# A change to a kernel

A Trainium2 kernel in raw Bass. Each change is traced through the code before it is run; then its result is given, and at the end why.

## The inputs

From the reference program:

~~~python
D_MODEL = 1024
BATCH = 1
SEQ = 1024
DEPTH = 1
GRID_W = 64
CTX_LEN = 256
EPS = 1e-6
CONV_CH = 256
CONV_WIDTH = 31
GDN_HEADS = 4
GDN_DK = 64
GDN_DV = 64
GDN_WIDTH = GDN_HEADS * GDN_DV
GDN_QKV = 2 * GDN_HEADS * GDN_DK + GDN_WIDTH
SHORT_CONV = 5
GDN_CHUNK = 64
HEAD_DIM = 64
ATTN_Q_HEADS = 8
ATTN_KV_HEADS = 2
ATTN_GROUP = ATTN_Q_HEADS // ATTN_KV_HEADS
ATTN_WIDTH = ATTN_Q_HEADS * HEAD_DIM
Q_BLOCK = 128
ROPE_THETA = 10000.0
MIX_WIDTH = CONV_CH + GDN_WIDTH + ATTN_WIDTH
N_GROUPS = 4
EXPERTS_PER_GROUP = 8
N_EXPERTS = N_GROUPS * EXPERTS_PER_GROUP
TOP_K = 2
D_EXPERT = 512
MOE_BLOCK = 128
IN_SIZES = (GDN_QKV, 2 * GDN_HEADS, 2 * GDN_HEADS,
            ATTN_KV_HEADS * HEAD_DIM, ATTN_KV_HEADS * HEAD_DIM,
            CONV_CH, CONV_CH, GDN_WIDTH, ATTN_WIDTH)
CTX_STATE_COLS = GDN_QKV + 4 * GDN_HEADS + 2 * ATTN_KV_HEADS * HEAD_DIM
D_IN = CTX_STATE_COLS + 2 * CONV_CH + GDN_WIDTH + ATTN_WIDTH
kernel_name = "hybrid_conv_deltanet_gqa_hmoe_dit"
~~~

The reference program's inputs, by name, type and shape:

~~~text
x: float32 [1, 1024, 1024]
c: float32 [1, 1024]
ctx: float32 [1, 256, 1024]
c_ctx: float32 [1024]
mod_w: float32 [1, 1024, 6144]
mod_b: float32 [1, 6144]
norm1_g: float32 [1, 1024]
norm2_g: float32 [1, 1024]
w_in: float32 [1, 1024, 2320]
conv_dw_w: float32 [1, 31, 256]
conv_dw_b: float32 [1, 256]
conv_ln_g: float32 [1, 256]
conv_ln_b: float32 [1, 256]
conv_pw_w: float32 [1, 256, 256]
conv_pw_b: float32 [1, 256]
gdn_conv_w: float32 [1, 5, 768]
gdn_a_log: float32 [1, 2, 4]
gdn_dt_bias: float32 [1, 2, 4]
gdn_norm_g: float32 [1, 64]
attn_q_norm_g: float32 [1, 64]
attn_k_norm_g: float32 [1, 64]
w_out: float32 [1, 1024, 1024]
router_group_w: float32 [1, 1024, 4]
router_group_b: float32 [1, 4]
router_expert_w: float32 [1, 1024, 32]
router_expert_b: float32 [1, 32]
expert_w_gate: float32 [1, 32, 1024, 512]
expert_w_up: float32 [1, 32, 1024, 512]
expert_w_down: float32 [1, 32, 512, 1024]
final_norm_g: float32 [1024]
~~~

## The kernel

This version passes the check below. Parts that the changes do not touch are left out, as marked.

~~~python
from contextlib import ExitStack
import concourse.bass as bass
from concourse import mybir
F32 = mybir.dt.float32
F32R = mybir.dt.float32r
I32 = mybir.dt.int32
U32 = mybir.dt.uint32
ALU = mybir.AluOpType
ACT = mybir.ActivationFunctionType
AX = mybir.AxisListType
P = 128
D = 1024
KT = D // P
L, LC = 1024, 256
NT, NCT = L // P, LC // P
TA = NT + NCT
TOK = L + LC
EPS = 1e-6
NH, HD = 4, 64
# ... lines 20 to 45 left out
    same = p // 64 == f // 64
    earlier = p < f
# ... lines 48 to 53 left out
    row = np.repeat(np.arange(L // 64), 64).astype(np.float32)
# ... lines 55 to 66 left out
def trunk(nc, x, c, ctx_in, c_ctx, mod_w, mod_b, norm1_g, norm2_g, w_in,
# ... lines 68 to 72 left out
    with ctx:
# ... lines 74 to 85 left out
        psum = ctx.enter_context(nc.psum_tensor("psum", [P, 8, 512], F32))
        def at(kb, *dims, dt=F32):
            n = 1
            for d in dims:
                n *= d
            o = int(kb * 256)
            v = arena[:, o:o + n] if o < CUT else small[:, o - CUT:o - CUT + n]
            if dt != F32:
                v = v.bitcast(dt)
            if len(dims) == 2:
                v = v.rearrange("p (a b) -> p a b", a=dims[0])
            elif len(dims) == 3:
                v = v.rearrange("p (a b c) -> p a b c", a=dims[0], b=dims[1])
            elif len(dims) == 4:
                v = v.rearrange("p (a b c d) -> p a b c d", a=dims[0], b=dims[1], c=dims[2])
            return v
# ... lines 102 to 179 left out
        s2_kt, s2_ktv, s2_ktl, s2_zo, s2_zk, s2_zero, s2_idr = (
            sem("s2_" + n) for n in ("kt", "ktv", "ktl", "zo", "zk", "zero", "idr"))
# ... lines 182 to 220 left out
        def evac_jobs(eng, me, n0, n1):
            for n in range(n0, n1):
# ... lines 223 to 228 left out
                if kind == "xT":
                    a0, na = GROUPS[i]
                    dst, src = hT[:, j, a0 * P:(a0 + na) * P], b[:, 0:na * P]
                    if e == "A":
                        nc.scalar.activation(dst, src, ACT.Copy).then_inc(done, 1)
# ... lines 234 to 250 left out
                elif kind == "kv":
                    nc.scalar.activation(ab[:, i, :], b[:, 0:16], ACT.Copy)
# ... lines 253 to 261 left out
                if e == "A":
                    nc.scalar.activation(dst, src, ACT.Copy).then_inc(done, 1)
# ... lines 264 to 333 left out
        def queries(act, n):
# ... lines 335 to 337 left out
            nc.scalar.activation(qT2[n % 4], psum[:, MISC, :], ACT.Copy).then_inc(s2_qt, 1)
# ... lines 339 to 363 left out
        def row_out(act, n):
# ... lines 365 to 367 left out
            nc.scalar.activation(qTm[n % 4], psum[:, MISC, :], ACT.Copy).then_inc(s2_rowv, 1)
# ... lines 369 to 371 left out
        def _(sp):
# ... lines 373 to 387 left out
            def x_in(a):
                src = ctx_in[0, a * P:(a + 1) * P, :] if a < NCT else x[0, (a - NCT) * P:(a - NCT + 1) * P, :]
# ... lines 390 to 471 left out
        def _(act):
# ... lines 473 to 494 left out
            for j in range(2, 4):
                last = nc.scalar.activation(modrow[0:2, j * 512:(j + 1) * 512], psum[32 * j:32 * j + 2, 0, :], ACT.Copy)
# ... lines 497 to 509 left out
            nc.scalar.activation(idr, ident, ACT.Copy).then_inc(s2_idr, 1)
            act.wait_ge(s_ssk, 1)
            nc.scalar.activation(ssh[:, 64:84], ssh[:, 64:84], ACT.Sqrt, bias=eps_h[:, 0:1], scale=1.0 / HD).then_inc(s_stdk, 1)
            def keys_out(g0):
                for g in range(g0, g0 + 3):
# ... lines 515 to 517 left out
                    nc.scalar.activation(kTh[:, v, o:o + w], psum[:, g % 3, 0:w], ACT.Copy).then_inc(s2_ktv, 1)
# ... lines 519 to 543 left out
        def _(dve):
# ... lines 545 to 652 left out
            nc.vector.tensor_copy(kn[:, 0:NCT], ksrc[:, 0:NCT])
            for t in range(NT):
                sn = ropet[:, t, 64:128].rearrange("p (a b c) -> p a b c", a=2, b=2)
                for hf in range(2):
                    nc.vector.tensor_tensor(rotated(ktmp[:, t])[:, :, :, hf, :], rotated(ksrc[:, NCT + t])[:, :, :, 1 - hf, :],
                                            sn[:, :, hf, :].unsqueeze(1).broadcast_to([P, KVH, 2, 16]), ALU.mult)
                last = nc.vector.tensor_tensor(kn[:, NCT + t], ksrc[:, NCT + t],
                                               ropet[:, t, 0:64].unsqueeze(1).broadcast_to([P, KVH, HD]), ALU.mult)
            link(last)
            link(nc.vector.tensor_tensor(kn[:, NCT:], kn[:, NCT:], ktmp[:, 0:NT], ALU.add))
# ... lines 663 to 693 left out
        def _(pe):
# ... lines 695 to 748 left out
            for n, (kind, i, j, e) in enumerate(jobs):
                if kind != "xT":
# ... lines 751 to 761 left out
                    for k in range(KT):
# ... lines 763 to 777 left out
                        else:
                            c0, m = (0, 256) if kind == "z" else (256, 512)
                            a = NCT + i
# ... lines 781 to 804 left out
                if n in (J_Q + 2, J_Q + 3):
# ... lines 806 to 808 left out
                    for g in range(3 * (n - J_Q - 2), 3 * (n - J_Q - 2) + 3):
# ... lines 810 to 812 left out
                        for i_ in range(KCH[ch][1] // P):
                            for r in (slice(0, 64), slice(64, 128)):
# ... lines 815 to 862 left out
        def _(dve):
# ... lines 864 to 873 left out
            def inverse(p, half_):
# ... lines 875 to 878 left out
                c_ = slice(256 * half_, 256 * half_ + 256)
# ... lines 880 to 903 left out
        def _(act):
# ... lines 905 to 915 left out
            def raw_out(p):
                hh, m = divmod(p, QH // 2)
                act.wait_ge(s2_pv, KTL * (p + 1))
                nc.scalar.activation(attnT[:, m, hh * 512:(hh + 1) * 512], psum[:, 7, :], ACT.Copy).then_inc(s2_ev, 1)
# ... lines 920 to 944 left out
        def _(pe):
            def scores(p, j, b):
# ... lines 947 to 953 left out
                keys = slice(j * P, (j + 1) * P)
# ... lines 955 to 981 left out
                for k in range(2):
                    last = nc.tensor.matmul(psum[:, MISC, :], wpw[:, k, m * P:(m + 1) * P],
                                            cacc[:, k, hh * 512:(hh + 1) * 512], start=k == 0, stop=k == 1)
                last.then_inc(s2_pwm, 1)
            def for_next(p, i):
                scores_for_max(pe, heads_of(p + 1)[i // 4], i % 4)
            pe.wait_ge(s2_pw, 16)
            for p in range(PAIRS):
                more = p + 1 < PAIRS
                for jj in range(KTL // 2):
                    scores(p, 2 * jj, 0)
                    scores(p, 2 * jj + 1, 0)
                    if more:
                        if jj == 0:
                            turn(pe, heads_of(p + 1)[0])
                        else:
                            for_next(p, (0, 2, 4, 7)[jj - 1])
                    scores(p, 2 * jj, 1)
                    scores(p, 2 * jj + 1, 1)
                    if p and jj == 1:
                        denominators(p - 1)
                    if more and jj == 3:
                        for_next(p, 5)
                    if p < 4 and jj == 4:
                        pointwise(p)
                    if jj:
                        values(p, 2 * jj - 2)
                        values(p, 2 * jj - 1)
                    elif p:
                        values(p - 1, KTL - 2)
                        values(p - 1, KTL - 1)
                    if more:
                        if jj == 0:
                            turn(pe, heads_of(p + 1)[1])
                        elif jj < 4:
                            for_next(p, (1, 3, 6)[jj - 1])
                        if jj == 3:
                            if p:
                                pe.wait_ge(s2_rec, 2 * p)
                            max_row(pe, 2 * p + 2)
                        if jj == 4:
                            if p < 4:
                                pe.wait_ge(s2_out, p + 1)
                            max_row(pe, 2 * p + 3)
            values(PAIRS - 1, KTL - 2)
            values(PAIRS - 1, KTL - 1)
            denominators(PAIRS - 1)
        middle.close()
        retire_semaphores()
        tok = at(41, TA, 3, NH, HD)
        u_all = at(71, TA, 2, NH, HD)
        wT_all = at(91, TA, NH, P)
        qgT_all = at(115, NT, NH, P)
        pT_all = at(0, NT, 2, NH * HD)
        zs = at(141, NT, 256)
        XT_all, Ln_all, X_all = at(71, TA, 8, HD), at(91, TA, 8, HD), at(111, TA, 8, HD)
        m_inc, m_low, m_16 = at(16, 2, HD), at(16.5, HD), at(16.75, HD)
        sqt = at(131, 2, 512)
        gU, decay = (at(131, 2, NH, HD), at(171, 2, NH, HD)), at(133, 2, 8, HD)
        kb, tmp = at(149, 8, HD), at(151, 1024)
        kqT, kbT = at(155, 2, 4, P), at(159, 2, 4, P)
        dlow, dinc = at(163, 2, 8, HD), at(167, 2, 8, HD)
        M_, WT_ = at(171, 2, 8, HD), at(175, 2, 8, HD)
        kvb = at(179, 2, NH, P)
        qg = at(183, NH, 2, HD)
        sysL = at(185, TA // 2, 16, 16)
        sysX, sysXT = (at(179, 4, 16, 16), at(138, 1, 16, 16)), (at(175, 4, 16, 16), at(137, 1, 16, 16))
        m_pre = at(187, 2, P)
        onesf, m_same = at(140, P), at(140.5, P)
        arow, dtrow = at(193, 8), at(193.03125, 8)
        gnr = at(193.0625, HD)
        AB = TA * 16
        o = 194.75
        gx, gy, gz = at(o + .625, TA, 2, NH), at(o + .9375, TA, 2, NH), at(o + 1.25, TA, 2, NH)
        beta, bexp = at(o + 1.5625, TA, 2, NH), at(o + 1.875, TA, 2, NH)
        gam, egam, ekd = at(o + 2.1875, TA, 2, NH), at(o + 2.5, TA, 2, NH), at(o + 2.8125, TA, 2, NH)
        glb = at(o + 3.125, 2, TA, NH)
        ssn = at(o + 3.4375, TA * 8)
        oss = at(o + 4.0625, NT * NH)
        e2 = at(o + 4.1875, 2)
# ... lines 1062 to 1068 stand in the diff
        gdnT = at(57, 2, L)
        low_h = nc.dram_tensor("low_blocks", (TA, P, 512), F32)
        inv_h = nc.dram_tensor("inverse_blocks", (2, 8, TA, 8 * 256), F32)
        low_dram, inv_dram = low_h.ap(), inv_h.ap()
        EARLY_K = (0, 1, 4, 5, 6, 7)
        early_mix = [convT[:, 0], convT[:, 1]] + [attnT[:, k] for k in range(4)]
        early_w = ([at(kb, 512) for kb in (201, 203, 205, 190.5, 127, 129)],
                   [at(kb, 512) for kb in (155, 157, 159, 161, 149, 163)])
        EARLY1 = 5
        EARLY = [(t, 0) for t in range(NT)] + [(t, 1) for t in range(EARLY1)]
        NE0 = 5
        NEK = len(EARLY_K)
        EARLY_BANK = (6, 7, 7, 7, 7, 0, 1, 6, 7, 0, 1, 6, 7)
        early_dram = nc.dram_tensor("early_out", (2, L, 512), F32).ap()
        def early_y(e):
            return at(123 + 2 * (e % 2), 512) if e < NE0 else at((167, 133)[e % 2], 512)
        def early_rows_of(e):
            t, hh = EARLY[e]
            return early_dram[hh, t * P:(t + 1) * P, :]
        third = ExitStack()
        b3 = third.enter_context(nc.Block())
        def sems(names):
            return (sem("s3_" + n) for n in names.split())
        s3_cst, s3_row, s3_one, s3_unit, s3_clear = sems("cst row one unit clear")
        s3_tr, s3_tra, s3_trd = sems("tr tra trd")
        s3_v, s3_a = sems("v a")
        s3_x, s3_sig, s3_abs, s3_g, s3_sq, s3_ssn, s3_stdn, s3_norm = sems("x sig abs g sq ssn stdn norm")
        s3_pre, s3_prev, s3_gl, s3_eg = sems("pre prev gl eg")
        s3_kb, s3_kq, s3_kqv, s3_gU, s3_gb, s3_E, s3_abd, s3_D = sems("kb kq kqv gU gb E abd D")
        s3_dlow, s3_dinc, s3_G, s3_Q, s3_L, s3_PT = sems("dlow dinc G Q L PT")
        s3_low = [sem("s3_low0"), sem("s3_low1")]
        s3_sys, s3_base, s3_back, s3_inv = ([sem(f"s3_{n}{g}") for g in range(2)] for n in ("sys", "base", "back", "inv"))
        s3_M, s3_WT, s3_WTv, s3_RT, s3_RX, s3_XT, s3_X = sems("M WT WTv RT RX XT X")
        s3_R32, s3_T0, s3_T1 = sems("R32 T0 T1")
        s3_ew0, s3_ew1, s3_ep, s3_ey = sems("ew0 ew1 ep ey")
        s3_esp, s3_est = ([sem(f"s3_{n}{i}") for i in range(2)] for n in ("esp", "est"))
        s3_kvb, s3_qg, s3_qgt, s3_w, s3_u, s3_wv, s3_uv, s3_qgv = sems("kvb qg qgt w u wv uv qgv")
        SLOTS = ((0, 4), (4, 1))
        LAST_TILE = (8, TA)
        def lat(t):
            return t >= NCT
        def group(t):
            return 0 if t < LAST_TILE[0] else 1
        def half(c_):
            return slice(64 * c_, 64 * c_ + 64)
        def heads(v):
            return v.unsqueeze(2).broadcast_to([v.shape[0], NH, HD])
        def wide(v):
            return v.rearrange("p d h -> p (d h)").unsqueeze(2).broadcast_to([P, 8, HD])
        def both(v):
            return v.unsqueeze(1).broadcast_to([P, 2, NH, HD])
        def parity(v, hp):
            return v.rearrange("p (d a b) n -> p d a b n", d=2, b=2)[:, :, :, hp, :]
        def bank(b):
            return psum[:, b, :].rearrange("p (a n) -> p a n", n=HD)
        def inverse_back(eng, g, n):
            s0, ns = SLOTS[g]
            for s in range(ns):
                for half_ in range(2):
                    t = 2 * (s0 + s) + half_
                    eng.dma_start(inv_dram[n, :, t], (sysXT, sysX)[n][g][64 * half_:64 * half_ + 64, s]).then_inc(s3_back[g], 16)
        def inverse_in(eng, g, n):
            s0, ns = SLOTS[g]
            v = (XT_all, X_all)[n]
            for m in range(8):
                rows = bass.AP(inv_h, ((n * 8 + m) * TA + 2 * s0) * 8 * 256, [[16, 16], [256, 16 * ns], [1, 16]])
                j = m % 4 * 16
                eng.dma_start(v[16 * m:16 * m + 16, 2 * s0:2 * s0 + 2 * ns, :, j:j + 16].rearrange("p t a j -> p (t a) j"),
                              rows).then_inc(s3_inv[g], 16)
        @b3.sync
        def _(sp):
            sp.dma_start(arow, drow(gdn_a_log)).then_inc(s3_row, 16)
            sp.dma_start(dtrow, drow(gdn_dt_bias)).then_inc(s3_row, 16)
            sp.dma_start(gnr, drow(gdn_norm_g)).then_inc(s3_row, 16)
            for w, k in zip(early_w[0], EARLY_K):
                sp.dma_start(w, w_out[0, k * P:(k + 1) * P, 0:512]).then_inc(s3_ew0, 16)
            sp.dma_start(m_pre, cst[:, M_PRE * P:(M_PRE + 2) * P].rearrange("p (a n) -> p a n", a=2)).then_inc(s3_cst, 16)
            sp.dma_start(m_same, cst[:, M_SAME * P:(M_SAME + 1) * P]).then_inc(s3_cst, 16)
            sp.dma_start(at(16, 4 * HD), cst[:, M_NARROW:M_NARROW + 4 * HD]).then_inc(s3_cst, 16)
            def collect(t):
# ... lines 1149 to 1187 left out
        def _(pool):
# ... lines 1189 to 1205 left out
            def masked_decay(t):
# ... lines 1207 to 1211 left out
                if lat(t):
                    if lat(t - 2):
                        pool.wait_ge(s3_PT, t - 1 - NCT)
# ... lines 1215 to 1238 left out
            def products(t):
# ... lines 1240 to 1247 left out
                if lat(t):
                    if t > NCT:
                        pool.wait_ge(s3_qgt, t - NCT)
# ... lines 1251 to 1276 left out
        def _(act):
# ... lines 1278 to 1281 left out
            def tokens(t):
                act.wait_ge(s3_tr, 2 * t + 1)
                nc.scalar.activation(tok[:, t, 0:2].rearrange("p a h d -> p (a h d)"), psum[:, 2 * t % 4, :], ACT.Copy
# ... lines 1285 to 1302 left out
            def transposed(t):
                act.wait_ge(s3_kq, t + 1)
                if t >= 2:
                    act.wait_ge(s3_G, t - 1)
                    if lat(t - 2):
                        act.wait_ge(s3_Q, t - 1 - NCT)
                na = 4 if lat(t) else 2
                nc.scalar.activation(kqT[:, t % 2, 0:na], psum[:, 0, 0:na * P].rearrange("p (a n) -> p a n", a=na), ACT.Copy)
                nc.scalar.activation(kbT[:, t % 2], psum[:, 1, :].rearrange("p (a n) -> p a n", a=4), ACT.Copy
# ... lines 1312 to 1317 left out
            def early_sums(e):
# ... lines 1319 to 1322 left out
                nc.scalar.activation(early_y(e), psum[:, EARLY_BANK[e], :], ACT.Copy).then_inc(s3_ey, 1)
# ... lines 1324 to 1336 left out
            for t in range(1, TA):
# ... lines 1338 to 1341 left out
                if t <= 5:
                    zeros = ident[:, 0:HD].unsqueeze(1).unsqueeze(1).broadcast_to([P, 2, 8, HD])
                    nc.scalar.activation(XT_all[:, 2 * t - 2:2 * t], zeros, ACT.Copy, scale=0.0).then_inc(s3_clear, 1)
# ... lines 1345 to 1363 left out
            def merged(t, level):
                act.wait_ge(s3_WT, 2 * t + 1 + level)
                for c_ in range(2):
                    last = nc.scalar.activation(WT_[half(c_), t % 2], bank(4 * (t % 2) + c_)[half(c_)], ACT.Copy)
                last.then_inc(s3_WTv, 1)
            def corner(t):
                act.wait_ge(s3_R32, t + 1)
                for c_ in range(2):
                    r = slice(64 * c_ + 32, 64 * c_ + 64)
                    last = nc.scalar.activation(X_all[r, t, 4:8, 0:32], bank(4 * (t % 2) + 2 + c_)[r, 4:8, 0:32], ACT.Copy)
                last.then_inc(s3_T1, 1)
            def outputs(t):
                act.wait_ge(s3_w, t + 1)
                if lat(t):
                    act.wait_ge(s3_qgt, t + 1 - NCT)
                b0 = 4 * (t % 2)
                for c_ in range(2):
                    last = nc.scalar.activation(wT_all[:, t, :, half(c_)], bank(b0 + c_)[:, 0:4], ACT.Copy)
                last.then_inc(s3_wv, 1)
                if lat(t):
                    act.wait_ge(s3_u, t + 1)
                    for i in range(2):
                        last = nc.scalar.activation(qgT_all[:, t - NCT, 2 * i:2 * i + 2],
                                                    psum[:, b0 + i, 256:512].rearrange("p (h n) -> p h n", h=2), ACT.Copy)
# ... lines 1388 to 1396 left out
        def _(dve):
# ... lines 1398 to 1441 left out
            def spans(t):
                dve.wait_ge(s3_gb, t + 1)
                if t >= 2:
                    dve.wait_ge(s3_dlow, t - 1)
                    if lat(t - 2):
                        dve.wait_ge(s3_dinc, t - 1 - NCT)
# ... lines 1448 to 1460 left out
            def scores(t):
                dve.wait_ge(s3_Q, t + 1 - NCT)
                dve.wait_ge(s3_dinc, t + 1 - NCT)
                for hp in range(2):
                    last = nc.vector.tensor_tensor(
                        parity(pT_all[:, t - NCT].rearrange("p d (h n) -> p (d h) n", n=HD), hp),
# ... lines 1467 to 1514 left out
            def corner(t):
                dve.wait_ge(s3_R32, t + 1)
                for c_ in range(2):
                    r = slice(64 * c_, 64 * c_ + 32)
# ... lines 1519 to 1535 left out
        def _(pe):
# ... lines 1537 to 1610 left out
            def gram(t):
# ... lines 1612 to 1627 left out
                if t == NCT:
                    pe.wait_ge(s3_gl, 4)
                    pe.wait_ge(s3_prev, 2)
                else:
                    pe.wait_ge(s3_PT, t - NCT)
# ... lines 1633 to 1660 left out
            def first(t):
# ... lines 1662 to 1667 left out
                if t == 1:
                    pe.wait_ge(s3_ey, len(EARLY))
                    pe.wait_ge(s3_PT, NT)
                    pe.wait_ge(s3_E, TA)
                if t >= 2:
                    pe.wait_ge(s3_wv, t - 1)
                    if lat(t - 2):
                        pe.wait_ge(s3_qgv, t - 1 - NCT)
                blocks(b0, t, M_[:, t % 2], XT_all[:, t]).then_inc(s3_WT, 1)
            def second(t):
                b0 = 4 * (t % 2)
                pe.wait_ge(s3_WTv, 2 * t + 1)
                if t >= 2:
                    pe.wait_ge(s3_uv, t - 1)
                blocks(b0, t, X_all[:, t], WT_[:, t % 2]).then_inc(s3_RT, 1)
                blocks(b0 + 2, t, WT_[:, t % 2], X_all[:, t]).then_inc(s3_RX, 1)
            def third_(t):
                pe.wait_ge(s3_XT, t + 1)
                blocks(4 * (t % 2), t, Ln_all[:, t], XT_all[:, t]).then_inc(s3_WT, 1)
            def fourth_(t):
                b0 = 4 * (t % 2)
                pe.wait_ge(s3_WTv, 2 * t + 2)
                pe.wait_ge(s3_X, t + 1)
                blocks(b0 + 2, t, X_all[:, t], WT_[:, t % 2], range(4))
                blocks(b0 + 2, t, WT_[:, t % 2], X_all[:, t], range(4, 8)).then_inc(s3_R32, 1)
            def outputs(t):
                b0 = 4 * (t % 2)
                pe.wait_ge(s3_T0, t + 1)
                pe.wait_ge(s3_T1, t + 1)
                pe.wait_ge(s3_kvb, t + 1)
                def inverse_t(d, h, r):
                    return XT_all[r, t, h] if d == 0 else X_all[r, t, 4 + h]
                for d in range(2):
                    for h in range(NH):
                        for c_ in range(2):
                            r = half(c_)
                            last = nc.tensor.matmul(psum[half(d), b0 + c_, h * HD:(h + 1) * HD], kvb[r, d, h, 0:64],
                                                    inverse_t(d, h, r), start=True, stop=True)
                last.then_inc(s3_w, 1)
                if lat(t):
                    pe.wait_ge(s3_qg, t + 1 - NCT)
                    for h in range(NH):
                        o = 256 + h % 2 * P
                        last = nc.tensor.transpose(psum[:, b0 + h // 2, o:o + P], qg[:, h].rearrange("p d n -> p (d n)"), ident)
                    last.then_inc(s3_qgt, 1)
                for d in range(2):
                    for h in range(NH):
                        for c_ in range(2):
                            r = half(c_)
                            a = 4 * d + h
                            last = nc.tensor.matmul(psum[r, b0 + 2 + c_, a * HD:(a + 1) * HD], inverse_t(d, h, r),
                                                    kvb[r, d, h, 64:128], start=True, stop=True)
                last.then_inc(s3_u, 1)
            first(0)
            second(0)
            for t in range(TA):
                third_(t)
                if t + 1 < TA:
                    first(t + 1)
                fourth_(t)
                if t + 1 < TA:
                    second(t + 1)
                outputs(t)
        third.close()
        retire_semaphores()
        STEPS = 2 * TA
        wo_kb = (133, 137, 149, 153, 173, 177, 181, 189)
        wo = [at(kb, D) for kb in wo_kb]
        x1 = at(65, NT, D)
        gate1 = at(97, D)
        xr = at(101, NT, D)
        early_in = at(157, NT, 512), at(0, EARLY1, 512)
        ORDER4 = [(t, 1) for t in range(EARLY1, NT)] + [(t, 1) for t in range(EARLY1)] + [(t, 0) for t in range(NT)]
        BOTH4 = [max(ORDER4.index((t, hh)) for hh in range(2)) + 1 for t in range(NT)]
        def chunk_of(i, d):
            g = i if d == 0 else (3 - i if i < 4 else 23 - i)
            return g // 2, g % 2
        xn = [at(4 * t if t < 4 else 25 + 4 * t, D) for t in range(NT)]
        fourth = ExitStack()
        b4 = fourth.enter_context(nc.Block())
# ... lines 1748 to 1755 stand in the diff
        def _(sp):
            for k in range(KT):
                sp.dma_start(wo[k], w_out[0, k * P:(k + 1) * P, :]).then_inc(s4_wo, 16)
            sp.wait_ge(s4_o, 2 * 16)
            sp.wait_ge(s4_S, 2 * STEPS)
            sp.dma_start(early_in[1], early_dram[1, 0:EARLY1 * P].rearrange("(t p) n -> p t n", p=P)).then_inc(s4_early1, 16)
            sp.dma_start(gate1, drow(gate_dram[0:1, :])).then_inc(s4_g1, 16)
            sp.dma_start(xr, x.rearrange("a (t p) n -> p (a t) n", p=P)).then_inc(s4_x, 16)
            sp.wait_ge(s4_v, 1)
            sp.dma_start(early_in[0], early_dram[0].rearrange("(t p) n -> p t n", p=P)).then_inc(s4_early0, 16)
        @b4.gpsimd
        def _(pool):
            nc.gpsimd.memset(S_, 0.0).then_inc(s4_zero, 1)
            for i in range(STEPS):
                for d in range(2):
                    t, c_ = chunk_of(i, d)
                    r = slice(64 * c_, 64 * c_ + 64)
                    rd = slice(64 * d, 64 * d + 64)
                    n = 2 * i + d
                    if n:
                        pool.wait_ge(s4_kd, n)
                    if i >= 2:
                        pool.wait_ge(s4_up, 2 * (i - 2) + d + 1)
                        if d == 0:
                            pool.wait_ge(s4_up, 2 * (i - 2) + 2)
                    nc.gpsimd.tensor_tensor(kd[r, i % 2], tok[r, t, 1], heads(ekd[r, t, d]), ALU.mult).then_inc(s4_kd, 1)
                if i:
                    pool.wait_ge(s4_S, 2 * i)
                else:
                    pool.wait_ge(s4_zero, 1)
                pool.wait_ge(s4_kd, 2 * i + 2)
                for d in range(2):
                    t, c_ = chunk_of(i, d)
                    rd = slice(64 * d, 64 * d + 64)
                    if d:
                        pool.wait_ge(s4_Sg, 2 * i + 1)
                    nc.gpsimd.tensor_tensor(Sg[rd], S_[rd, i % 2], heads(glb[rd, c_, t]), ALU.mult).then_inc(s4_Sg, 1)
        @b4.scalar
        def _(act):
            for i in range(4, STEPS):
                for d in range(2):
# ... lines 1797 to 1807 stand in the diff
                m, hh = divmod(n, 2)
                act.wait_ge(s4_yt, n + 1)
                nc.scalar.activation(gdnT[:, m, hh * 512:(hh + 1) * 512], psum[:, n, :], ACT.Copy).then_inc(s4_yv, 1)
            for t in range(NT):
                act.wait_ge(s4_res, BOTH4[t])
                if t:
                    act.wait_ge(s4_ssq, t)
                nc.scalar.activation(psum[:, 0:2, :].rearrange("p a n -> p (a n)"), x1[:, t], ACT.Square,
                                     accum_out=ssq[:, t:t + 1]).then_inc(s4_ssq, 1)
                act.wait_ge(s4_ssq, t + 1)
                nc.scalar.activation(rstd[:, t:t + 1], ssq[:, t:t + 1], ACT.Sqrt, bias=epst, scale=1.0 / D
                                     ).then_inc(s4_rms, 1)
        @b4.vector
        def _(dve):
            link = [0]
            def chain(ins):
                link[0] += 1
                bump(dve, s4_v, ins, link[0])
            for i in range(STEPS):
                for d in range(2):
                    t, c_ = chunk_of(i, d)
                    r = slice(64 * c_, 64 * c_ + 64)
                    dve.wait_ge(s4_wS, 2 * i + d + 1)
                    if i >= 2 and d == 0:
                        dve.wait_ge(s4_up, 2 * i - 2)
                        if i >= 6:
                            dve.wait_ge(s4_o2, 2 * (i - 6) + 2)
                    nc.vector.tensor_tensor(vn[r, i % 2], u_all[r, t, d],
                                            psum[r, d, 0:256].rearrange("p (h n) -> p h n", h=NH), ALU.subtract
                                            ).then_inc(s4_vn, 1)
                for d in range(2):
                    t, c_ = chunk_of(i, d)
                    rd = slice(64 * d, 64 * d + 64)
                    dve.wait_ge(s4_up, 2 * i + d + 1)
                    dve.wait_ge(s4_Sg, 2 * i + d + 1)
                    if i >= 1 and d == 0:
                        dve.wait_ge(s4_Sg, 2 * i)
                        if i >= 5:
                            dve.wait_ge(s4_o1, 2 * (i - 5) + 2)
# ... lines 1847 to 1861 stand in the diff
            chain(nc.vector.tensor_tensor(osq, otok, otok, ALU.mult))
            nc.vector.tensor_reduce(oss, osq.rearrange("p t h n -> p (t h) n"), AX.X, ALU.add).then_inc(s4_oss, 1)
            dve.wait_ge(s4_std, 1)
            chain(nc.vector.reciprocal(oss, oss))
            ov = otok.rearrange("p t h n -> p (t h) n")
            chain(nc.vector.tensor_tensor(ov, ov, oss.unsqueeze(2).broadcast_to([P, NT * NH, HD]), ALU.mult))
            chain(nc.vector.tensor_tensor(ov, ov, gnr.unsqueeze(1).broadcast_to([P, NT * NH, HD]), ALU.mult))
            nc.vector.tensor_tensor(of, of, zs, ALU.mult).then_inc(s4_y, 1)
            dve.wait_ge(s4_g1, 16)
            dve.wait_ge(s4_x, 16)
            def normalise(t):
                dve.wait_ge(s4_rms, t + 1)
                nc.vector.reciprocal(rstd[:, t:t + 1], rstd[:, t:t + 1]).then_inc(s4_rrms, 1)
                dve.wait_ge(s4_rrms, t + 1)
                if t == 4:
                    dve.wait_ge(s4_yt, 4)
                nc.vector.tensor_scalar(xn[t], x1[:, t], rstd[:, t:t + 1], None, ALU.mult).then_inc(s4_xn, 1)
            for n, (t, hh) in enumerate(ORDER4):
                cols = slice(hh * 512, (hh + 1) * 512)
                dve.wait_ge(s4_mm, n + 1)
                nc.vector.tensor_tensor(x1[:, t, cols], psum[:, 4 + n % 4, :], gate1[:, cols], ALU.mult).then_inc(s4_ev, 1)
                dve.wait_ge(s4_ev, n + 1)
                nc.vector.tensor_tensor(x1[:, t, cols], x1[:, t, cols], xr[:, t, cols], ALU.add).then_inc(s4_res, 1)
                if t and n + 1 == BOTH4[t]:
                    normalise(t - 1)
            normalise(NT - 1)
        @b4.tensor
        def _(pe):
            pe.wait_ge(s4_zero, 1)
            for i in range(STEPS):
                for d in range(2):
                    t, c_ = chunk_of(i, d)
                    r, rd = slice(64 * c_, 64 * c_ + 64), slice(64 * d, 64 * d + 64)
                    if i:
                        pe.wait_ge(s4_S, 2 * (i - 1) + d + 1)
                        pe.wait_ge(s4_vn, 2 * (i - 1) + d + 1)
                    for h in range(NH):
                        last = nc.tensor.matmul(psum[r, d, h * HD:(h + 1) * HD], wT_all[rd, t, h, r], S_[rd, i % 2, h],
                                                start=True, stop=True)
                    last.then_inc(s4_wS, 1)
                if i >= 4:
# ... lines 1903 to 1913 stand in the diff
                    r, rd = slice(64 * c_, 64 * c_ + 64), slice(64 * d, 64 * d + 64)
                    pe.wait_ge(s4_kd, 2 * i + d + 1)
                    pe.wait_ge(s4_vn, 2 * i + d + 1)
                    if i:
                        pe.wait_ge(s4_S, 2 * i)
                    for h in range(NH):
                        last = nc.tensor.matmul(psum[rd, 2 + c_, h * HD:(h + 1) * HD], kd[r, i % 2, h], vn[r, i % 2, h],
                                                start=True, stop=True)
                    last.then_inc(s4_up, 1)
                if i >= 4:
# ... lines 1924 to 1935 stand in the diff
            def sums(n):
                t, hh = ORDER4[n]
                if hh and t >= EARLY1:
                    project(n, early_k)
                else:
                    if hh:
                        pe.wait_ge(s4_early1, 16)
                    else:
                        pe.wait_ge(s4_early0, 16)
                    nc.tensor.matmul(psum[:, 4 + n % 4, :], ident, early_in[hh][:, t], start=True, stop=False)
            def project(n, ks):
                t, hh = ORDER4[n]
                for k in ks:
                    last = nc.tensor.matmul(psum[:, 4 + n % 4, :], mix[k][:, t * P:(t + 1) * P],
                                            wo[k][:, hh * 512:(hh + 1) * 512], start=k == 0, stop=k == late_k[-1])
                return last
            pe.wait_ge(s4_wo, 16 * KT)
            pe.wait_ge(s4_o, 2 * 16)
            for n in range(4):
                sums(n)
            pe.wait_ge(s4_y, 1)
            for n in range(4):
                m, hh = divmod(n, 2)
                for t in range(4):
                    last = nc.tensor.transpose(psum[:, n, t * P:(t + 1) * P],
                                               otok[:, hh * 4 + t, 2 * m:2 * m + 2].rearrange("p h n -> p (h n)"), ident)
                last.then_inc(s4_yt, 1)
            pe.wait_ge(s4_yv, 4)
            for n in range(2 * NT):
                if n >= 4:
                    pe.wait_ge(s4_ev, n - 3)
                    sums(n)
                project(n, late_k).then_inc(s4_mm, 1)
        fourth.close()
        retire_semaphores()
        STEPS6 = [BLOCKS6[b] for b in ORDER6]
        NS = len(STEPS6)
        LOOP_ROW = LOOP_BLOCK * P
        assert sorted(ORDER6) + [LOOP_BLOCK] == list(range(len(BLOCKS6)))
        owner6, final6 = {}, {}
        for s in range(NS):
            for h, (_, _, r) in enumerate(STEPS6[s]):
                owner6.setdefault(r, (s, h))
                final6[r] = s
        loop_rank = BLOCKS6[LOOP_BLOCK][0][2]
        def first_row(s):
            return ORDER6[s] * P
        h2T = at(101, 2, KT, 512)
        wr = at(97, KT, NG + NE)
        lgT = at(98.5, 2, 512)
        lg = at(162, NT, NG + NE)
        gpad, gmax = at(164, NT, 8), at(164.25, NT, 8)
        gidx, gidf = at(164.5, NT, 8, dt=U32), at(164.75, NT, 1)
        gexp, gsum = at(165, NT, NG), at(165.25, NT)
        inG, le = at(166, NT, NE), at(167, NT, NE)
        m1, i1 = at(168, NT, 8), at(168.25, NT, 8, dt=U32)
        m2, i2 = at(168.5, NT, 8), at(168.75, NT, 8, dt=U32)
        sel1, sel2, selS = at(169, NT, NE), at(170, NT, NE), at(171, NT, NE)
        before = at(172, NE, NT + 1)
        chosen, go_on = at(57, NE, NT + 1), at(58.5, NE, NT + 1)
        pos, late = at(174, NT, NE), at(175, NT, NE)
        more = at(176, NE, 8)
        cnt, key, over, nbs, bend, bst, zer = (at(177 + .125 * i, NE) for i in range(7))
        base_cap, diff, ranked = at(178, 2, NE), at(178.25, NE), at(178.375, NE)
        base, cap = base_cap[:, 0], base_cap[:, 1]
        gt, gt2, onehot = (at(179 + .125 * i, NE) for i in range(3))
        keyc, rkc, exf = at(179.5, 1), at(179.53125, 1), at(179.625, NE + 1)
        ended = at(57, NE, NE)
        blkf = at(184, NE)
        slf1, slf2 = at(184.75, NT), at(184.875, NT)
        e_row, g_row, j_row, b_row = at(186, NE), at(186.25, NE), at(186.5, 8), at(186.75, NE)
        rev_row, rev_col, e_col = at(187, NE), at(187.25, 1), at(187.3125, 1)
        rbias = at(188, NG + NE)
        early, ones5 = at(190, P), at(190.5, P)
        places = at(180, 2, P)
        i1f, i2f, e2, wsum = at(191.5, NT, 1), at(191.625, NT, 1), at(191.75, NT), at(191.875, NT)
        w1, w2 = at(202.5, NT), at(202.625, NT)
        slot1, slot2 = at(202.75, NT, dt=I32), at(202.875, NT, dt=I32)
        exs, loop_e, loop_n = at(203, NE, dt=I32), at(203.25, NE + 1, dt=I32), at(203.5, 1, dt=I32)
        NB = NX
# ... lines 2016 to 2113 left out
        def _(act):
# ... lines 2115 to 2121 left out
            nc.scalar.activation(lgT[0:NG + NE, 0], psum[0:NG + NE, 4, :], ACT.Copy).then_inc(s5_lta, 1)
# ... lines 2123 to 2127 left out
            nc.scalar.activation(table, psum[:, 4, 0:NB], ACT.Copy).then_inc(s5_table, 1)
            nc.scalar.activation(wtab, psum[:, 4, NB:2 * NB], ACT.Copy)
            nc.scalar.activation(loop_w[:, 1:], psum[:, 4, 2 * NB - NL:2 * NB], ACT.Copy)
            b = NB + first_row(NS - 1) // P
            nc.scalar.activation(loop_w[:, 0:1], psum[:, 4, b:b + 1], ACT.Copy).then_inc(s5_table, 1)
# ... lines 2133 to 2252 left out
        def _(pe):
# ... lines 2254 to 2273 left out
            for hh, copied in enumerate((s5_lta, s5_ltd)):
                pe.wait_ge(copied, 1)
                r = slice(64 * hh, 64 * hh + ne)
# ... lines 2277 to 2398 left out
        def _(act):
# ... lines 2400 to 2408 left out
            def hidden(s):
                act.wait_ge(s6_H, s + 1)
                nc.scalar.activation(hT, psum[:, 6, :].rearrange("p (k n) -> p k n", k=FT), ACT.Copy).then_inc(s6_hT, 1)
# ... lines 2412 to 2505 left out
        def _(pe):
# ... lines 2507 to 2533 left out
            def gate(s):
# ... lines 2535 to 2538 left out
                product(0, xT, landed("G", s), KT, slice(0, FE)).then_inc(s6_G, 1)
            def up(s):
                if not isinstance(s, int) or s:
                    pe.wait_ge(s6_h, s)
                product(1, xT, landed("U", s), KT, slice(0, FE)).then_inc(s6_U, 1)
            def down(s, ws=None):
# ... lines 2545 to 2548 left out
                for hh in range(2):
                    last = product(4 + hh, hT, ws, FT, slice(512 * hh, 512 * hh + 512))
# ... lines 2551 to 2558 left out
            def step(s, before_):
                gate(s)
                up(s)
# ... lines 2562 to 2574 left out
            def residual(t, rows, first, last_):
                for hh in range(2):
                    c = slice(512 * hh, 512 * hh + 512)
# ... lines 2578 to 2611 left out
~~~

## The check

Each version is built for the chip and then run in the instruction-level simulator with its race detector on. The run must end, and the outputs must be finite and agree with the reference within bounds. A version can fail by a data race, a semaphore race, a deadlock, NaN or inf, wrong values, a read of memory that it has not written, or a refusal by the build. The simulator fills memory that was never written with NaN and refuses most reads of bytes that still belong to an earlier tile. The race detector takes semaphore waits and drains, with what follows from them, as order. Queue order serves between TensorE's matmuls and transposes, except in the row-tile case below; on another engine it does not order a compute instruction's write after an earlier compute instruction's read, whatever the distance. It also counts as data races, when nothing orders them, two engines on one PSUM bank and 32-partition quadrant, reads included; two matmuls from different row tiles of one tiling mode into one bank and quadrant; and two Pool instructions in which different Q7 cores both read or both write the same 16 partitions, the cores being counted from each operand's start partition. A wait on an engine's compute instruction covers its earlier compute instructions. Most reads of SBUF or PSUM bytes last written under another tensor's name are refused, padding included.

## Change 1, to the kernel above

~~~diff
--- before.py
+++ after.py
@@ -1062,7 +1062,6 @@
         S_ = at(111, 2, NH, HD)
         Sg = at(113, NH, HD)
         vn, kd = at(131, 2, NH, HD), at(185, 2, NH, HD)
-        o1s = at(187, 2, NH, HD)
         o_f = at(157, 2, NT, NH * HD)
         otok = at(41, NT, NH, HD)
         osq = at(49, NT, NH, HD)
@@ -1748,8 +1747,8 @@
         def sems4(names):
             return (sem("s4_" + n) for n in names.split())
         s4_wo, s4_x, s4_g1 = sems4("wo x g1")
-        s4_zero, s4_kd, s4_wS, s4_vn, s4_up, s4_S, s4_Sg, s4_o1, s4_o1c, s4_o2, s4_o = sems4(
-            "zero kd wS vn up S Sg o1 o1c o2 o")
+        s4_zero, s4_kd, s4_wS, s4_vn, s4_up, s4_S, s4_Sg, s4_o1, s4_o2, s4_o = sems4(
+            "zero kd wS vn up S Sg o1 o2 o")
         s4_v, s4_oss, s4_std, s4_y, s4_yt, s4_yv, s4_mm, s4_ev, s4_res = sems4("v oss std y yt yv mm ev res")
         s4_ssq, s4_rms, s4_rrms, s4_xn, s4_early0, s4_early1 = sems4("ssq rms rrms xn early0 early1")
         @b4.sync
@@ -1797,11 +1796,8 @@
                     t, c_ = chunk_of(i, d)
                     r = slice(64 * c_, 64 * c_ + 64)
                     n = 2 * (i - 4) + d
-                    act.wait_ge(s4_o1, n + 1)
-                    if n >= 4:
-                        act.wait_ge(s4_o, n - 2 if d == 0 else n - 3)
-                    nc.scalar.activation(o1s[r, i % 2].rearrange("p h n -> p (h n)"), psum[r, 4 + d, 0:256], ACT.Copy
-                                         ).then_inc(s4_o1c, 1)
+                    act.wait_ge(s4_o2, n + 1)
+                    nc.scalar.activation(o_f[r, d, t - NCT], psum[r, 4 + 2 * (i % 2) + d, 0:256], ACT.Copy).then_inc(s4_o, 1)
             act.wait_ge(s4_oss, 1)
             nc.scalar.activation(oss, oss, ACT.Sqrt, bias=epst, scale=1.0 / HD).then_inc(s4_std, 1)
             for n in range(4):
@@ -1847,15 +1843,6 @@
                     nc.vector.tensor_tensor(S_[rd, (i + 1) % 2], Sg[rd],
                                             psum[rd, 2 + c_, 0:256].rearrange("p (h n) -> p h n", h=NH), ALU.add
                                             ).then_inc(s4_S, 1)
-                if i >= 4:
-                    for d in range(2):
-                        t, c_ = chunk_of(i, d)
-                        r = slice(64 * c_, 64 * c_ + 64)
-                        n = 2 * (i - 4) + d
-                        dve.wait_ge(s4_o1c, n + 1)
-                        dve.wait_ge(s4_o2, n + 1)
-                        nc.vector.tensor_tensor(o_f[r, d, t - NCT], o1s[r, i % 2].rearrange("p h n -> p (h n)"),
-                                                psum[r, 6 + c_, 0:256], ALU.add).then_inc(s4_o, 1)
             dve.wait_ge(s4_o, 2 * 16)
             of = otok.rearrange("p t h n -> p t (h n)")
             chain(nc.vector.tensor_tensor(of, o_f[:, 0], o_f[:, 1], ALU.add))
@@ -1903,11 +1890,11 @@
                     for d in range(2):
                         t, c_ = chunk_of(i, d)
                         r, rd = slice(64 * c_, 64 * c_ + 64), slice(64 * d, 64 * d + 64)
-                        if i >= 5:
-                            pe.wait_ge(s4_o1c, 2 * (i - 5) + d + 1)
+                        if i >= 6:
+                            pe.wait_ge(s4_o, 2 * (i - 6) + d + 1)
                         for h in range(NH):
-                            last = nc.tensor.matmul(psum[r, 4 + d, h * HD:(h + 1) * HD], qgT_all[rd, t - NCT, h, r],
-                                                    S_[rd, i % 2, h], start=True, stop=True)
+                            last = nc.tensor.matmul(psum[r, 4 + 2 * (i % 2) + d, h * HD:(h + 1) * HD], qgT_all[rd, t - NCT, h, r],
+                                                    S_[rd, i % 2, h], start=h == 0, stop=False)
                         last.then_inc(s4_o1, 1)
                 for d in range(2):
                     t, c_ = chunk_of(i, d)
@@ -1924,12 +1911,10 @@
                     for d in range(2):
                         t, c_ = chunk_of(i, d)
                         r = slice(64 * c_, 64 * c_ + 64)
-                        if i >= 5:
-                            pe.wait_ge(s4_o, 2 * (i - 5) + 2)
                         for h in range(NH):
-                            last = nc.tensor.matmul(psum[r, 6 + c_, h * HD:(h + 1) * HD],
+                            last = nc.tensor.matmul(psum[r, 4 + 2 * (i % 2) + d, h * HD:(h + 1) * HD],
                                                     pT_all[r, t - NCT, d, h * HD:(h + 1) * HD], vn[r, i % 2, h],
-                                                    start=True, stop=True)
+                                                    start=False, stop=h == NH - 1)
                         last.then_inc(s4_o2, 1)
             mix = [convT[:, 0], convT[:, 1], gdnT[:, 0], gdnT[:, 1]] + [attnT[:, k] for k in range(4)]
             early_k, late_k = EARLY_K, (2, 3)
~~~

### Trace

1. The diff, in order.
 - Hunk 1 drops `o1s = at(187, 2, NH, HD)`, 2 KiB of the arena at 187.
 - Hunk 2 drops semaphore `s4_o1c`.
 - Hunk 3 (scalar): the PSUM-to-`o1s` copy becomes a copy of `psum[r, 4 + 2 * (i % 2) + d, 0:256]` into `o_f[r, d, t - NCT]`, after `s4_o2 >= n + 1`, incrementing `s4_o`.
 - Hunk 4 (vector): the add of `o1s` and bank `6 + c_`, with its waits on `s4_o1c` and `s4_o2`, goes.
 - Hunk 5 (tensor, first product): the bank moves from `4 + d` to `4 + 2 * (i % 2) + d`, the flags become `start=h == 0, stop=False`, and the wait becomes `s4_o >= 2 * (i - 6) + d + 1` for i >= 6.
 - Hunk 6 (tensor, second product): the bank moves from `6 + c_` to the same new bank, the flags become `start=False, stop=h == NH - 1`, and the wait on `s4_o` goes.

2. Indices. `chunk_of(i, 0)` gives g = i, so c_ = i % 2. For d = 1 and i >= 4, g = 23 - i, so c_ = 1 for even i and 0 for odd i.
 - i = 4: d=0 has t=2, c_=0, bank 4; d=1 has g=19, t=9, c_=1, bank 5.
 - i = 5: d=0 has c_=1, bank 6; d=1 has g=18, c_=0, bank 7.
 - i = 19: d=0 has t=9, c_=1, bank 6; d=1 has g=4, t=2, c_=0, bank 7.

 Every t - NCT lies in 0..7, in range for `o_f` and `qgT_all`. Each bank keeps one r throughout: bank 4 r=0..63, bank 5 r=64..127, bank 6 r=64..127, bank 7 r=0..63.

3. Do the accumulate flags give the right sum? The h = 0 matmul with start clears the written bits of the bank over the two quadrants of r. Heads 1 to 3 without start then find clear bits at their own columns and overwrite. The second product finds set bits at all 256 columns and adds. No other group opens in that bank and quadrant pair between the two: `wS` uses banks 0 and 1, and `up` uses banks 2 and 3. In issue order the arithmetic is sound.

4. Is the scalar read of each bank ordered? At i = 4, d = 0, n = 0, it waits for `s4_o2 >= 1`, which the second product's last matmul raises. The bank's next writer is step 6, which waits for `s4_o >= 2 * 0 + 0 + 1 = 1`. For i = 19, d = 1 the wait is 28, which is step 17, d = 1. The read and the next write are therefore ordered. ScalarE may read PSUM and write fp32 to SBUF, and both sides hold 256 elements on the same partitions.

5. Which waits left with the removed vector block, and do others relied on them? `vn` reuse is held by `dve.wait_ge(s4_o2, 2 * (i - 6) + 2)`, which is step i-2. `S_` reuse is held by `dve.wait_ge(s4_o1, 2 * (i - 5) + 2)`, which is step i-1. Both stay. `s4_o` now rises on ScalarE alone and reaches 32, which the sync, vector and tensor waits of `2 * 16` still meet. The final add reads `o_f` after `dve.wait_ge(s4_o, 2 * 16)`.

6. Is the reuse of one bank by both products ordered on TensorE? The contraction rows decide. The first product takes `qgT_all[rd, ...]` and `S_[rd, ...]`, with rd = 64*d onward. The second takes `pT_all[r, ...]` and `vn[r, ...]`, with r = 64*c_ onward. Both have 64 rows and 64 output partitions.
 - i = 4, d = 0: both on rows 0..63. d = 1: both on rows 64..127. Same row tile, so queue order serves.
 - i = 5, d = 0: the first product runs on rows 0..63 and the second on rows 64..127, both writing `psum[64:128, 6, 0:256]`.
 - i = 5, d = 1: rows 64..127 first, then rows 0..63, both writing `psum[0:64, 7, 0:256]`.

 The Trainium skill's PSUM page states that different row tiles may not access one bank at the same time and that software must synchronise them, and that such writes into one bank and quadrant raise the collision. A completion wait is therefore needed between the two at odd i.

7. Does any wait between them cover the first product of the same step? Between them stand the `up` matmuls with `s4_kd >= 2i+d+1`, `s4_vn >= 2i+d+1` and `s4_S >= 2i`. At i = 5:
 - `s4_S >= 10` is the state update of step 4; behind it stands `s4_o1 >= 2 * (4 - 5) + 2` at most, and that wait is only made from i = 5 onward, so it cannot reach step 5's first product.
 - `s4_vn >= 11` and `12` come after `s4_wS >= 11` and `12`. Those increments sit on the `wS` matmuls, which are issued before the first product of step 5, so they cover only what stands earlier.
 - `s4_kd >= 11` and `12` follow `s4_up` of step 3.

 None waits for `s4_o1 >= 3` or `4`. The second product itself has no wait left. The `up` matmuls in between do not close it either: PE does not wait for their completion before issuing the second product.

8. Could the old layout have had the same crossing? It used bank `4 + d` for the first product, always row tile d, and bank `6 + c_` for the second, always row tile c_. `wS` keeps bank d with rows d, and `up` keeps bank `2 + c_` with rows c_. Each bank there had one row tile; the change mixes them in banks 6 and 7.

9. Remaining places. Removing `o1s` frees space only, and no printed line still names it or `s4_o1c`. Banks 4 to 7 pass to `sums(n)` behind `pe.wait_ge(s4_o, 2 * 16)`. For even i the next step on a bank follows a scalar read, which itself follows the second product. No wait forms a cycle: step i's first product needs only `s4_o` of step i-2, whose inputs are already issued.

10. Weighing. The arithmetic, the `s4_o` counts and the reuse of `o_f` hold. The fault is in banks 6 and 7 at every odd step from 5 to 19, where two row tiles write the same bank and quadrants with no completion order between them. The missing order is structural, so the detector should meet it first at i = 5 on any schedule. A data race is forecast.

Verdict before the run: it fails with a data race (chance of passing: 5 in 100).

### Result

The version failed with a data race.

~~~text
PsumBankConflict: PSUM bank conflict (core 0): PE WRITE(psum) and the earlier PE WRITE(psum) both use PSUM bank 6, partitions 64-95, and nothing orders them: the earlier instruction is PE instruction #3230 and engine PE is only synchronized with PE instructions through #3226. PSUM collision: two Tensor Engine matmuls from different row tiles (stationary operands at SBUF partitions 0 and 64, tiling mode 64x64) write the same PSUM bank quadrant (partitions 64-127 and 64-127) without ordering. The PE array runs different row tiles of one tiling mode concurrently; on trn2 this is NRT error 1004 (PSUM_COLLISION) at 4 or more fp32 columns per matmul and silently wrong sums at 1-2 columns.
Prior Instruction I-8485 :  PE Matmult out=[dt.float32@psum_set+265408:[[4096, 64], [1, 64]]] in=[dt.float32@arena_set+28864:[[49788, 64], [1, 64]], dt.float32@arena_set+29888:[[49788, 64], [1, 64]]] start_tensor_calc=False stop_tensor_calc=False tile_size=(64, 64) tile_position=(0, 64)  update:S[s4_o1]++1
Current Instruction I-8504 :  PE Matmult out=[dt.float32@psum_set+265216:[[4096, 64], [1, 64]]] in=[dt.float32@arena_set+3220224:[[49788, 64], [1, 64]], dt.float32@arena_set+3186432:[[49788, 64], [1, 64]]] start_tensor_calc=False stop_tensor_calc=False tile_size=(64, 64) tile_position=(64, 64) 
~~~

## Trying a fix

Steps 6 and 7 found this: I-8485 is step 5's first product into bank 6, I-8504 its second, and PE is synchronized only through #3226, before #3230. The second product needs a wait on `s4_o1` for its own step and direction. Bank 7 has the same slip, and one line in the loop over `d` cures both.

~~~diff
--- before.py
+++ after.py
@@ -1912,4 +1912,5 @@
                         t, c_ = chunk_of(i, d)
                         r = slice(64 * c_, 64 * c_ + 64)
+                        pe.wait_ge(s4_o1, 2 * (i - 4) + d + 1)
                         for h in range(NH):
                             last = nc.tensor.matmul(psum[r, 4 + 2 * (i % 2) + d, h * HD:(h + 1) * HD],
~~~

`s4_o1` rises on the last head of each first product, so count `2 * (i - 4) + d + 1` covers all four heads before the second product starts. At i = 5 the counts are 3 and 4; at i = 19 the last is 32, the total raised. The increments are issued earlier on the same queue, so no deadlock follows. Reuse of a bank two steps later stays behind `s4_o`. The remaining risk is a fault in the accumulate flags or the moved copy that the first message hid. Chance of passing: 93 in 100.

The patched version passed the check.

The run confirms that one wait per direction orders both products in banks 6 and 7, and that the flags, counts and bank reuse hold in the simulator; the patched version was not run on a chip. It cures the fault and keeps the whole change. The second product gives up starting before its own first product completes. At even i, where both products share a row tile, the wait is more order than needed.

## Why change 1 failed

The rule that decides the case is that queue order on TensorE does not serve across row tiles of one tiling mode: two of them may write one bank and quadrant only with a completion wait or an explicit drain between. It stands in the check and on the Trainium skill's PSUM page.

Before the change, separate banks protected these lines: `4 + d` always took its rows from `rd`, and `6 + c_` always from `r`.

The page makes such overlap a real PSUM_COLLISION (1004). Whether these two products overlap on a chip, with twelve matmuls and waits for VectorE between them, is not run and not settled.

The trace in hindsight. The forecast was right, by the right cause. Steps 6 and 7 decided it, and they hold.

Step 9 says "step i's first product needs only `s4_o` of step i-2", but it also stands behind `pe.wait_ge(s4_S, 2 * (i - 1) + d + 1)` and the matching `s4_vn` wait, both from step i-1. No cycle follows, as those need no later step.

The patched version settles for the simulator the questions of steps 3 to 5 on accumulate flags, bank reuse and removed waits.

To carry over. When two matmul groups of one tiling mode come to write one PSUM bank and quadrant, whether to accumulate or not, compare the start partitions of their contraction operands on every loop parity; where the row tiles differ, look for a wait, direct or through other engines, that covers the first group's completion, or for an explicit drain, since TensorE queue order does not cover that pair.
